# A change to a kernel

A Trainium2 kernel in raw Bass. Each change is traced through the code before it is run; then its result is given, and at the end why.

## The inputs

From the reference program:

~~~python
D_MODEL = 1024
BATCH = 1
SEQ = 512
DEPTH = 2
SB_HEADS = 8
SB_HEAD_DIM = 64
D_SB = SB_HEADS * SB_HEAD_DIM
MLA_HEADS = 8
MLA_NOPE_DIM = 64
MLA_ROPE_DIM = 32
MLA_QK_DIM = MLA_NOPE_DIM + MLA_ROPE_DIM
MLA_V_DIM = 64
MLA_Q_RANK = 256
MLA_KV_RANK = 128
D_MLA_OUT = MLA_HEADS * MLA_V_DIM
ROPE_THETA = 10000.0
D_MIX = D_SB + D_MLA_OUT
D_IN = 3 * D_SB + MLA_Q_RANK + MLA_KV_RANK + MLA_ROPE_DIM
Q_BLOCK = 128
PEER_HEADS = 8
PEER_N_KEYS = 128
PEER_N_EXPERTS = PEER_N_KEYS * PEER_N_KEYS
PEER_KEY_DIM = 256
PEER_HALF = PEER_KEY_DIM // 2
PEER_TOPK = 16
TOKEN_CHUNK = 128
DEEPNORM_ALPHA = (2.0 * DEPTH) ** 0.25
DEEPNORM_BETA = (8.0 * DEPTH) ** -0.25
LN_EPS = 1e-5
RMS_EPS = 1e-6
kernel_name = "hymba_sb_mla_peer_deepnorm"
_drawn_inputs = setup_inputs
def setup_inputs(seed: int = 0) -> dict:
    key = jax.random.key(seed)
    ks = jax.random.split(key, 16)
    f32 = jnp.float32
    nrm = lambda k, shape: jax.random.normal(k, shape, f32)
    x = nrm(ks[0], (BATCH, SEQ, D_MODEL))
    col_scale = jnp.concatenate([jnp.ones((2 * D_SB,), f32), jnp.full((D_SB,), DEEPNORM_BETA, f32),
                                 jnp.ones((D_IN - 3 * D_SB,), f32)])
    w_in = nrm(ks[1], (DEPTH, D_MODEL, D_IN)) * D_MODEL ** -0.5 * col_scale
    g_cq = 1.0 + 0.02 * nrm(ks[2], (DEPTH, MLA_Q_RANK))
    w_uq = nrm(ks[3], (DEPTH, MLA_Q_RANK, MLA_HEADS * MLA_QK_DIM)) * MLA_Q_RANK ** -0.5
    g_ckv = 1.0 + 0.02 * nrm(ks[4], (DEPTH, MLA_KV_RANK))
    kv_scale = jnp.concatenate([jnp.ones((MLA_NOPE_DIM,), f32), jnp.full((MLA_V_DIM,), DEEPNORM_BETA, f32)])
    w_ukv = (nrm(ks[5], (DEPTH, MLA_KV_RANK, MLA_HEADS, MLA_NOPE_DIM + MLA_V_DIM)) * MLA_KV_RANK ** -0.5
             * kv_scale).reshape(DEPTH, MLA_KV_RANK, MLA_HEADS * (MLA_NOPE_DIM + MLA_V_DIM))
    w_o = nrm(ks[6], (DEPTH, D_MIX, D_MODEL)) * D_MIX ** -0.5 * DEEPNORM_BETA
    ln1_g = 1.0 + 0.02 * nrm(ks[7], (DEPTH, D_MODEL))
    ln1_b = 0.02 * nrm(ks[8], (DEPTH, D_MODEL))
    peer_wq = nrm(ks[9], (DEPTH, D_MODEL, PEER_HEADS * PEER_KEY_DIM)) * D_MODEL ** -0.5
    peer_keys = nrm(ks[10], (DEPTH, PEER_HEADS, 2, PEER_N_KEYS, PEER_HALF)) * PEER_HALF ** -0.5
    peer_u = nrm(ks[11], (DEPTH, PEER_N_EXPERTS, D_MODEL)) * D_MODEL ** -0.5
    peer_v = nrm(ks[12], (DEPTH, PEER_N_EXPERTS, D_MODEL)) * DEEPNORM_BETA
    ln2_g = 1.0 + 0.02 * nrm(ks[13], (DEPTH, D_MODEL))
    ln2_b = 0.02 * nrm(ks[14], (DEPTH, D_MODEL))
    return {"x": x, "w_in": w_in, "g_cq": g_cq, "w_uq": w_uq, "g_ckv": g_ckv, "w_ukv": w_ukv,
            "w_o": w_o, "ln1_g": ln1_g, "ln1_b": ln1_b, "peer_wq": peer_wq, "peer_keys": peer_keys,
            "peer_u": peer_u, "peer_v": peer_v, "ln2_g": ln2_g, "ln2_b": ln2_b}
def setup_inputs(seed=0):
    import zlib
    import numpy as np
    out = dict(_drawn_inputs(seed))
    spreads = {}
    factors = {'g_cq': 7.889, 'g_ckv': 5.46}
    for name, (base, spread) in spreads.items():
        noise = np.random.default_rng([zlib.crc32(name.encode()), seed]).standard_normal(out[name].shape)
        drawn = base * np.exp(spread * noise) if base else spread * noise
        out[name] = __import__('jax').numpy.asarray(drawn.astype(out[name].dtype))
    for name, factor in factors.items():
        out[name] = (out[name] * factor).astype(out[name].dtype)
    return out
~~~

## The kernel

This version passes the check below. Parts that the changes do not touch are left out, as marked.

~~~python
import math
from contextlib import ExitStack, contextmanager
import numpy as np
import concourse.bass as bass
from concourse import mybir
F32 = mybir.dt.float32
F32R = mybir.dt.float32r
U32 = mybir.dt.uint32
ALU = mybir.AluOpType
ACT = mybir.ActivationFunctionType
AX_X = mybir.AxisListType.X
P = 128
DEPTH = 2
S = 512
D = 1024
NT = S // P
ND = D // P
HALF = D // 2
HD = 64
PAIRS = 4
# ... lines 21 to 23 left out
ROPE = 32
QK = HD + ROPE
# ... lines 26 to 28 left out
P_HEADS = 8
TOPK = 16
ALPHA = (2.0 * DEPTH) ** 0.25
LN_EPS = 1e-5
RMS_EPS = 1e-6
NEG = -3.0e38
PACK = {4: 0, 3: 512, 1: 896, 2: 1024}
PACKED = 1280
SB_AT = {s: PACK[NT - s] for s in range(NT)}
LA_AT = {t: PACK[t + 1] for t in range(NT)}
class Chain:
    def __init__(self, eng, sem, credit=0, passed=None):
        self.passed = passed
        self.eng, self.sem, self.credit, self.base, self.n = eng, sem, credit, credit, 0
    def link(self, instruction):
        instruction.then_inc(self.sem, 1)
        self.n += 1
        self.eng.wait_ge(self.sem, self.base + self.n)
# ... lines 47 to 49 left out
    def turn(self, i, per):
        self.base, self.n, self.per = i * per + self.credit, 0, per
    def turned(self, count):
        assert self.n == self.per, (self.n, self.per)
        self.base, self.n = count * self.per + self.credit, 0
@contextmanager
def phase(nc, names):
    with ExitStack() as ctx:
        sems = [ctx.enter_context(nc.semaphore(n)) for n in names]
        with nc.Block(no_gpsimd_drain=True) as block:
            yield (block, *sems)
        nums = sorted(s.num for s in sems)
        assert nums == list(range(nums[0], nums[0] + len(nums)))
        nc.all_engine_barrier(sems_to_clear=range(nums[0], nums[-1] + 1))
CREDIT = 1
def give_credit(block, sems):
    @block.gpsimd
    def _(pool):
        for sem in sems:
            pool.sem_inc(sem, CREDIT)
def cols(ap, start, n):
    return ap[:, start:start + n]
def make_constants(nc, c, rope_cos, rope_sin):
    with phase(nc, ["filled", "selected", "tables_in"]) as (block, filled, selected, tables_in):
# ... lines 74 to 91 left out
        def _(sp):
            sp.dma_start(c.cos[HD:QK, :], rope_cos).then_inc(tables_in, 16)
            sp.dma_start(c.sin[HD:QK, :], rope_sin).then_inc(tables_in, 16)
# ... lines 95 to 107 left out
def transpose_x(nc, c):
    with phase(nc, ["turned", "copied"]) as (block, turned, copied):
        @block.tensor
        def _(pe):
            for k in range(ND):
# ... lines 113 to 117 left out
                mm.then_inc(turned, 1)
        @block.scalar
        def _(act):
            for k in range(ND):
                act.wait_ge(turned, k + 1)
                nc.scalar.copy(c.xt[:, k, :], c.psum[:, k % 4, :]).then_inc(copied, 1)
def split_x(nc, c, x_hi, x_lo):
    with phase(nc, ["high_done", "low_done"]) as (block, high_done, low_done):
        @block.scalar
        def _(act):
            for k in range(ND):
                nc.scalar.copy(x_hi[:, k, :], c.xt[:, k, :]).then_inc(high_done, 1)
# ... lines 130 to 135 left out
def latents(nc, c, m, l, w_in, g_cq, g_ckv):
    with ExitStack() as ctx:
# ... lines 138 to 143 left out
        rot = ctx.enter_context(nc.sbuf_tensor("lat_rot", [P, S], F32))
        names = ["w_in_", "projected", "roped", "squared", "rooted", "dve_chain", "norm_done", "turned"]
        with phase(nc, names) as (block, loaded, projected, roped, squared, rooted, chain, norm_done, turned):
# ... lines 147 to 158 left out
            def _(pe):
# ... lines 160 to 171 left out
                for k in range(3):
# ... lines 173 to 175 left out
                    mm.then_inc(turned, 1)
            @block.scalar
            def _(act):
# ... lines 179 to 185 left out
                act.wait_ge(chain, 2)
                nc.scalar.activation(stat[:, 0, :], stat[:, 1, :], ACT.Sqrt).then_inc(rooted, 1)
            @block.vector
            def _(dve):
# ... lines 190 to 197 left out
                for t in range(NT):
                    nc.vector.tensor_scalar(normed[:, t, 0:Q_RANK], c.psum[:, t, 0:Q_RANK],
                                            stat[:, 1, t:t + 1], None, ALU.mult)
                    nc.vector.tensor_scalar(normed[:, t, Q_RANK:], c.psum[:, t, Q_RANK:LATENT],
                                            stat[:, 1, NT + t:NT + t + 1], None, ALU.mult).then_inc(norm_done, 1)
                dve.wait_ge(roped, 2)
                nc.vector.tensor_tensor(rot[HD:QK, :], c.psum[HD:QK, 4, :], c.cos[HD:QK, :], ALU.mult)
                ch.link(nc.vector.tensor_tensor(m.k_rope[HD:QK, :], c.psum[HD:QK, 5, :], c.sin[HD:QK, :], ALU.mult))
                ch.link(nc.vector.tensor_tensor(m.k_rope[HD:QK, :], m.k_rope[HD:QK, :], rot[HD:QK, :], ALU.add))
                for e in range(2):
                    nc.vector.tensor_copy(m.k_full[HD:QK, e, :], m.k_rope[HD:QK, :])
                for k in range(3):
                    dve.wait_ge(turned, k + 1)
                    ins = nc.vector.tensor_scalar(m.lat_t[:, k, :], c.psum[:, k, :], g[:, k:k + 1], None, ALU.mult)
                ch.link(ins)
def stick_breaking(nc, c, m, l, w_in):
    with ExitStack() as ctx:
        def sb(name, shape):
            return ctx.enter_context(nc.sbuf_tensor(name, shape, F32))
# ... lines 217 to 222 left out
        names = ["w_here", "projected", "evacuated", "scored", "sized", "logged", "soft_done", "masked",
                 "summed", "weighed", "ready", "mixed", "stored", "act_chain", "passed"]
        with phase(nc, names) as (block, w_here, projected, evacuated, scored, sized, logged, soft_done,
                                  masked, summed, weighed, ready, mixed, stored, act_chain, passed):
            z = [c.flat[:, 1536 * e:1536 * e + PACKED] for e in range(2)]
            @block.sync
            def _(sp):
                with sp.Fori(0, PAIRS) as p:
                    sp.wait_ge(projected, p * 3 + CREDIT)
                    for n in range(3):
                        sp.dma_start(w[:, n], w_in[bass.ds(l, 1), :, bass.ds(p * P + n * D_SB, P)]
                                     .rearrange("o (c p) n -> p (o c) n", p=P)).then_inc(w_here, 16)
            @block.tensor
            def _(pe):
                with pe.Fori(0, PAIRS) as p:
                    pe.wait_ge(w_here, p * 48 + 48)
                    for n in range(2):
                        if n == 0:
                            pe.wait_ge(stored, p + CREDIT)
# ... lines 242 to 246 left out
                    for e in range(2):
                        for s in (0, 1, 3, 2):
                            mm = nc.tensor.matmul(cols(z[e], SB_AT[s], S - s * P),
                                                  k_[HD * e:HD * (e + 1), s * P:(s + 1) * P],
                                                  q[HD * e:HD * (e + 1), s * P:], start=s != 3, stop=False,
                                                  skip_group_check=True)
                        mm.then_inc(scored, 1)
# ... lines 254 to 259 left out
                    for e in range(2):
                        pe.wait_ge(masked, p * 2 + e + 1)
                        for j in range(NT):
                            for s in range(j + 1):
                                out = cols(z[e], SB_AT[s] + (j - s) * P, S - j * P)
                                mm = nc.tensor.matmul(out, (c.neg_tri if s == j else c.neg_ones)[:],
                                                      cols(soft[:, e], SB_AT[j], S - j * P),
# ... lines 267 to 269 left out
                    for e in range(2):
                        pe.wait_ge(ready, p * 2 + e + 1)
                        for s in range(NT):
                            mm = nc.tensor.matmul(c.psum[HD * e:HD * (e + 1), 7, s * P:],
                                                  v[:, s, HD * e:HD * (e + 1)],
                                                  cols(wts[:, e], SB_AT[s], S - s * P),
                                                  start=s == 0, stop=s == NT - 1, skip_group_check=True)
                    mm.then_inc(mixed, 1)
            @block.scalar
            def _(act):
                with act.Fori(0, PAIRS) as p:
                    act.wait_ge(projected, p * 3 + 1 + CREDIT)
                    nc.scalar.mul(q[:], c.psum[:, 6, :], HD ** -0.5).then_inc(evacuated, 1)
                    act.wait_ge(projected, p * 3 + 2 + CREDIT)
                    nc.scalar.copy(k_[:], c.psum[:, 7, :]).then_inc(evacuated, 1)
                    for e in range(2):
                        act.wait_ge(scored, p * 2 + e + 1)
                        nc.scalar.activation(size[:, e], z[e], ACT.Abs).then_inc(sized, 1)
                        act.wait_ge(sized, p * 2 + e + 1)
                        nc.scalar.activation(size[:, e], size[:, e], ACT.Exp, scale=-1.0).then_inc(act_chain, 1)
                        act.wait_ge(act_chain, p * 2 + e + 1)
                        nc.scalar.activation(size[:, e], size[:, e], ACT.Ln, bias=c.ones[:, 0:1]).then_inc(logged, 1)
                    act.wait_ge(projected, p * 3 + 3 + CREDIT)
                    nc.scalar.copy(v[:].rearrange("p t n -> p (t n)"), c.psum[:, 6, :]).then_inc(evacuated, 1)
                    for e in range(2):
                        act.wait_ge(summed, p * 2 + e + 1)
                        nc.scalar.activation(wts[:, e], z[e], ACT.Exp).then_inc(weighed, 1)
                    act.wait_ge(mixed, p + 1)
                    nc.scalar.copy(m.mixed_t[:, bass.ds(p, 1), :].rearrange("p o t -> p (o t)"),
                                   c.psum[:, 7, :]).then_inc(stored, 1)
            @block.vector
            def _(dve):
                with dve.Fori(0, PAIRS) as p:
                    for e in range(2):
                        dve.wait_ge(logged, p * 2 + e + 1)
                        nc.vector.scalar_tensor_tensor(out=soft[:, e], in0=z[e], scalar=0.0, in1=size[:, e],
                                                       op0=ALU.max, op1=ALU.add).then_inc(soft_done, 1)
            @block.gpsimd
            def _(pool):
                for sem in (projected, stored):
                    pool.sem_inc(sem, CREDIT)
                with pool.Fori(0, PAIRS) as p:
                    for sem, done, tile in ((soft_done, masked, soft), (weighed, ready, wts)):
                        for e in range(2):
                            pool.wait_ge(sem, p * 2 + e + 1)
                            pool.sem_inc(passed, 1)
                            for s in range(NT):
                                diag = cols(tile[:, e], SB_AT[s], P)
                                ins = nc.gpsimd.affine_select(out=diag, in_=diag, compare_op=ALU.is_gt, fill=0.0,
                                                              base=0, pattern=[[1, P]], channel_multiplier=-1)
                            ins.then_inc(done, 1)
def latent_attention(nc, c, m, l, w_uq, w_ukv):
    with ExitStack() as ctx:
        def sb(name, shape):
# ... lines 324 to 330 stand in the diff
        probs = sb("la_probs", [P, 2, PACKED])
        probs_t = sb("la_probs_t", [P, 2, PACKED])
        peak = sb("la_peak", [P, 2, NT])
        bias = sb("la_bias", [P, 2, NT])
# ... lines 335 to 366 stand in the diff
                        for k in range(2):
# ... lines 368 to 388 stand in the diff
                            for t in range(s, NT):
                                mm = nc.tensor.transpose(cols(sc[e], SB_AT[s] + (t - s) * P, P),
                                                         cols(probs[:, e], LA_AT[t] + s * P, P), c.ident[:])
                        mm.then_inc(turned, 1)
                    pe.wait_ge(v_out, p + 1)
                    for e in range(2):
                        pe.wait_ge(turned_out, p * 2 + e + 1 + CREDIT)
                        for s in range(NT):
                            mm = nc.tensor.matmul(c.psum[HD * e:HD * (e + 1), 7, s * P:],
                                                  v[:, s, HD * e:HD * (e + 1)],
# ... lines 399 to 413 stand in the diff
                        for t in range(NT):
                            at = cols(probs[:, e], LA_AT[t], (t + 1) * P)
                            ins = nc.scalar.activation(at, cols(sc[e], LA_AT[t], (t + 1) * P), ACT.Exp,
# ... lines 417 to 441 stand in the diff
                            diag = cols(sc[e], LA_AT[t] + t * P, P)
                            ins = nc.vector.tensor_tensor(diag, diag, c.neg_mask[:], ALU.add)
                        ch.link(ins)
                        for t in range(NT):
                            ins = nc.vector.reduce_max(peak[:, e, t:t + 1], cols(sc[e], LA_AT[t], (t + 1) * P), AX_X)
# ... lines 447 to 460 stand in the diff
    ch.link(ins)
    ch.link(nc.vector.bn_aggr(ln.mv[:, t, :], ln.stats[:, t].rearrange("p h s -> p (h s)")))
    nc.vector.tensor_scalar(ln.var[:, t:t + 1], ln.mv[:, t, 1:2], LN_EPS, None, ALU.add).then_inc(ln.var_done, 1)
    dve.wait_ge(ln.rooted, t + 1)
    ch.link(nc.vector.reciprocal(ln.rstd[:, t:t + 1], ln.root[:, t:t + 1]))
    ch.link(nc.vector.tensor_scalar(c.x[:, t, :], c.x[:, t, :], ln.mv[:, t, 0:1], ln.rstd[:, t:t + 1],
                                    ALU.subtract, ALU.mult))
    ch.link(nc.vector.tensor_tensor(c.x[:, t, :], c.x[:, t, :], ln.g[:], ALU.mult))
    ch.link(nc.vector.tensor_tensor(c.x[:, t, :], c.x[:, t, :], ln.b[:], ALU.add))
class Norm:
    def __init__(self, nc, ctx, name):
        def sb(part, shape):
            return ctx.enter_context(nc.sbuf_tensor(f"{name}_{part}", shape, F32))
        self.g, self.b = sb("g", [P, D]), sb("b", [P, D])
        self.stats, self.mv = sb("stats", [P, NT, 2, 6]), sb("mv", [P, NT, 2])
        self.var, self.root, self.rstd = sb("var", [P, NT]), sb("root", [P, NT]), sb("rstd", [P, NT])
def project_out(nc, c, m, l, w_o, ln_g, ln_b):
    with ExitStack() as ctx:
        w = ctx.enter_context(nc.sbuf_tensor("w_out", [P, ND, D], F32))
        ln = Norm(nc, ctx, "ln1")
        with phase(nc, ["w_here", "params_here", "projected", "dve_chain", "var_done", "rooted"]) as (
                block, w_here, params_here, projected, chain, ln.var_done, ln.rooted):
            @block.sync
            def _(sp):
                sp.dma_start(w[:], w_o[bass.ds(l, 1)].rearrange("o (c p) n -> p (o c) n", p=P)).then_inc(w_here, 16)
                sp.dma_start(ln.g[:], ln_g[bass.ds(l, 1)].broadcast_to([P, D])).then_inc(params_here, 16)
                sp.dma_start(ln.b[:], ln_b[bass.ds(l, 1)].broadcast_to([P, D])).then_inc(params_here, 16)
            @block.tensor
            def _(pe):
                pe.wait_ge(w_here, 16)
                for t in range(NT):
                    for h in range(2):
                        for k in range(ND):
                            mm = nc.tensor.matmul(c.psum[:, 2 * t + h, :], m.mixed_t[:, k, t * P:(t + 1) * P],
                                                  w[:, k, h * HALF:(h + 1) * HALF], start=k == 0, stop=k == ND - 1)
                        mm.then_inc(projected, 1)
            @block.vector
            def _(dve):
                ch = Chain(dve, chain)
                dve.wait_ge(params_here, 32)
                for t in range(NT):
                    for h in range(2):
                        dve.wait_ge(projected, 2 * t + h + 1)
                        half = c.x[:, t, h * HALF:(h + 1) * HALF]
                        ins = nc.vector.scalar_tensor_tensor(out=half, in0=half, scalar=ALPHA,
                                                             in1=c.psum[:, 2 * t + h, :], op0=ALU.mult, op1=ALU.add)
                    ch.link(ins)
                    layer_norm_steps(nc, dve, ch, c, ln, t, None)
            @block.scalar
            def _(act):
                for t in range(NT):
                    act.wait_ge(ln.var_done, t + 1)
                    nc.scalar.activation(ln.root[:, t:t + 1], ln.var[:, t:t + 1], ACT.Sqrt).then_inc(ln.rooted, 1)
def residual_norm(nc, c, l, ffn, ln_g, ln_b):
    with ExitStack() as ctx:
        ln = Norm(nc, ctx, "ln2")
        with phase(nc, ["params_here", "dve_chain", "var_done", "rooted"]) as (
                block, params_here, chain, ln.var_done, ln.rooted):
            @block.sync
            def _(sp):
                sp.dma_start(ln.g[:], ln_g[bass.ds(l, 1)].broadcast_to([P, D])).then_inc(params_here, 16)
                sp.dma_start(ln.b[:], ln_b[bass.ds(l, 1)].broadcast_to([P, D])).then_inc(params_here, 16)
            @block.vector
            def _(dve):
                ch = Chain(dve, chain)
                dve.wait_ge(params_here, 32)
                for t in range(NT):
                    ch.link(nc.vector.scalar_tensor_tensor(out=c.x[:, t, :], in0=c.x[:, t, :], scalar=ALPHA,
                                                           in1=ffn[:, t, :], op0=ALU.mult, op1=ALU.add))
# ... lines 530 to 535 left out
def route(nc, c, r, l, w_q, keys):
    with ExitStack() as ctx:
        def sb(name, shape, dt=F32):
            return ctx.enter_context(nc.sbuf_tensor(name, shape, dt))
# ... lines 540 to 555 left out
        names = ["w_here0", "w_here1", "key_here", "keys_turned", "q_made", "keys_out", "q_out", "scored",
                 "score_out", "hit_made", "looked_up", "dve_chain", "passed"]
        PER = 11
        with phase(nc, names) as (block, w_here0, w_here1, key_here, keys_turned, q_made, keys_out, q_out, scored,
                                  score_out, hit_made, looked_up, chain, passed):
            w_here = (w_here0, w_here1)
            @block.sync
            def _(sp):
                with sp.Fori(0, P_HEADS) as h:
                    sp.wait_ge(keys_turned, h + CREDIT)
                    sp.dma_start(key[:], keys[bass.ds(l, 1), bass.ds(h, 1)]
                                 .rearrange("o h c n k -> n (o h c) k")).then_inc(key_here, 16)
                    for half in range(2):
                        sp.wait_ge(q_made, h * 2 + half + 1)
                        sp.dma_start(w[:, half], w_q[bass.ds(l, 1), :, bass.ds(h * (2 * P) + half * P, P)]
                                     .rearrange("o (c p) n -> p (o c) n", p=P)).then_inc(w_here[half], 16)
            @block.gpsimd
            def _(pool):
                nc.gpsimd.memset(hit[:], 0.0).then_inc(looked_up, 2)
                for sem, n in ((keys_turned, CREDIT), (q_made, 2), (keys_out, CREDIT), (score_out, CREDIT),
                               (chain, PER)):
                    pool.sem_inc(sem, n)
                with pool.Fori(0, P_HEADS) as h:
                    for half in range(2):
                        pool.wait_ge(hit_made, h * 2 + half + 1)
                        nc.gpsimd.tensor_tensor(
                            hit[:, half], hit[:, half],
                            best_key[:, :, half, :].unsqueeze(2).broadcast_to([P, NT, TOPK, TOPK]),
                            ALU.mult).then_inc(looked_up, 1)
            @block.tensor
            def _(pe):
                with pe.Fori(0, P_HEADS) as h:
                    pe.wait_ge(key_here, h * 16 + 16)
                    pe.wait_ge(keys_out, h + CREDIT)
# ... lines 590 to 592 left out
                    for half in range(2):
                        pe.wait_ge(w_here[half], h * 16 + 16)
# ... lines 595 to 597 left out
                        mm.then_inc(q_made, 1)
                    pe.wait_ge(keys_out, h + 1 + CREDIT)
                    pe.wait_ge(q_out, h * 2 + 2)
                    pe.wait_ge(score_out, h + CREDIT)
# ... lines 602 to 606 left out
                    mm.then_inc(scored, 1)
            @block.scalar
            def _(act):
                with act.Fori(0, P_HEADS) as h:
                    act.wait_ge(keys_turned, h + 1 + CREDIT)
                    nc.scalar.copy(key_t[:].rearrange("p c k -> p (c k)"), c.psum[:, 0, 0:2 * P]).then_inc(keys_out, 1)
                    for half in range(2):
                        act.wait_ge(q_made, h * 2 + half + 1 + 2)
                        nc.scalar.copy(q[:, half, :], c.psum[:, 1 + half, :]).then_inc(q_out, 1)
                    act.wait_ge(scored, h + 1)
                    act.wait_ge(chain, h * PER + 2)
# ... lines 618 to 620 left out
            def _(dve):
                ch = Chain(dve, chain, PER, passed)
                def top16(pairs):
                    for values, spare, out, at in pairs:
                        ins = nc.vector.max(out[:, 0:8], values)
# ... lines 626 to 628 left out
                    for values, spare, out, at in pairs:
                        ins = nc.vector.match_replace(spare, out[:, 0:8], values, NEG)
                    ch.link_plain(ins)
                    for values, spare, out, at in pairs:
                        ins = nc.vector.max(out[:, 8:16], spare)
                    ch.link_plain(ins)
                    for values, spare, out, at in pairs:
                        ins = nc.vector.max_index(at[:, 8:16], out[:, 8:16], spare)
                    ch.link_plain(ins)
                with dve.Fori(0, P_HEADS) as h:
                    ch.turn(h, PER)
                    dve.wait_ge(score_out, h + 1 + CREDIT)
# ... lines 641 to 659 left out
                    for half in range(2):
                        ins = nc.vector.tensor_tensor(
# ... lines 662 to 670 left out
def gates(nc, c, r):
    with ExitStack() as ctx:
        def sb(name, shape):
            return ctx.enter_context(nc.sbuf_tensor(name, shape, F32))
        e = sb("gt_exp", [P, NT, P_HEADS, TOPK])
        total = sb("gt_total", [P, NT * P_HEADS])
        share = sb("gt_share", [P, NT * P_HEADS])
        with phase(nc, ["dve_chain", "exped", "turned", "evacuated"]) as (block, chain, exped, turned, evacuated):
# ... lines 679 to 681 left out
            def _(dve):
# ... lines 683 to 685 left out
                dve.wait_ge(exped, 1)
# ... lines 687 to 690 left out
            def _(act):
                act.wait_ge(chain, 1)
                nc.scalar.activation(e[:], e[:], ACT.Exp).then_inc(exped, 1)
                for n in range(3):
                    act.wait_ge(turned, n + 1)
                    nc.scalar.copy(r.turned[:, n, :], c.psum[:, n, :]).then_inc(evacuated, 1)
            @block.tensor
            def _(pe):
                for n, tile in enumerate((r.index[:, 0, :, 1:], r.index[:, 1, :, 1:], e)):
                    if n == 2:
                        pe.wait_ge(chain, 4)
# ... lines 702 to 704 left out
                    mm.then_inc(turned, 1)
def spread_gates(nc, c, r, gate_dram):
    RING = 8
    GATE_RING = 4
    GROUPS = P // 4
    BODY = 8
# ... lines 711 to 714 left out
    with ExitStack() as ctx:
        hot_j = ctx.enter_context(nc.sbuf_tensor("sg_hot_j", [P, RING, 4, N_KEYS], F32))
        gate_i = ctx.enter_context(nc.sbuf_tensor("sg_gate_i", [P, GATE_RING, 4, N_KEYS], F32))
        apart = ctx.enter_context(nc.sbuf_tensor("sg_apart", [P, 4, N_KEYS], F32))
# ... lines 719 to 723 left out
        with phase(nc, names) as (block, made, hot_pool, hot_act, hot_dve, staged, apart_done, passed, multiplied,
# ... lines 725 to 729 left out
            def _(pool):
                pool.sem_inc(multiplied, RING)
                pool.sem_inc(evacuated, RING)
                pool.sem_inc(hot_pool, by["P"])
                pool.sem_inc(hot_act, by["A"])
                with pool.Fori(0, TURNS) as i:
                    for g in range(BODY):
# ... lines 737 to 741 left out
                        for n in range(4):
                            ins = nc.gpsimd.tensor_scalar(hot_j[:, g % RING, n, :], c.count_keys[:],
                                                          pool_j[:, g, n:n + 1], None, ALU.is_equal)
                        ins.then_inc(hot_pool, 1)
            @block.vector
            def _(dve):
                with dve.Fori(0, TURNS) as i:
                    for g in range(BODY):
                        at4 = bass.ds(i * (4 * BODY) + 4 * g, 4)
                        if ONE_HOT_BY[g] == "P":
                            dve.wait_ge(hot_pool, i * by["P"] + nth(g))
                            nc.vector.tensor_copy(pool_j[:, g, :], r.turned[:, 1, at4]).then_inc(staged, 1)
                        dve.wait_ge(multiplied, i * BODY + (g + 1 + RING - GATE_RING))
                        for n in range(4):
                            at = bass.ds(i * (4 * BODY) + (4 * g + n), 1)
                            ins = nc.vector.tensor_scalar(gate_i[:, g % GATE_RING, n, :], c.count_keys[:],
                                                          r.turned[:, 0, at], r.turned[:, 2, at],
                                                          ALU.is_equal, ALU.mult)
                        ins.then_inc(made, 1)
# ... lines 761 to 778 left out
            def _(act):
                def one_hot(i, t, g):
# ... lines 781 to 783 left out
                    for n in range(4):
                        at = bass.ds(i * (4 * BODY) + (t * P + 4 * g + n), 1)
                        ins = nc.scalar.activation(apart[:, n, :], c.count_keys[:], ACT.Abs,
                                                   bias=r.turned[:, 1, at], scale=-1.0)
                    ins.then_inc(apart_done, 1)
# ... lines 789 to 793 left out
                def turn(i, t, first):
                    for g in range(BODY):
                        if ONE_HOT_BY[g] == "A":
                            one_hot(i, t, g)
                        if g >= LAG or not first:
                            empty(i, t, g - LAG)
# ... lines 800 to 821 left out
def experts(nc, c, l, x_hi, x_lo, ffn, peer_u, peer_v, gate_dram):
    GB = 2
    BODY = 2 * GB
    TURNS = N_KEYS // BODY
    with ExitStack() as ctx:
        def sb(name, shape, dt=F32):
            return ctx.enter_context(nc.sbuf_tensor(name, shape, dt))
# ... lines 829 to 840 left out
        with phase(nc, names) as (block, *sems):
# ... lines 842 to 845 left out
            def _(sp):
                def load(i, s, first):
                    at = bass.ds(i * (BODY * P) + s * P, P) if not first else slice(s * P, (s + 1) * P)
                    key = bass.ds(i * BODY + s, 1) if not first else slice(s, s + 1)
                    if not first:
                        sp.wait_ge(u_turned, i * (2 * BODY) + (2 * (s + 1) - 2 * BODY))
                    sp.dma_start(u[:, s, :], peer_u[bass.ds(l, 1), at].rearrange("o p d -> (o p) d")
                                 ).then_inc(u_here[s], 16)
                    if not first:
                        sp.wait_ge(gated, i * BODY + (s + 1 - BODY))
                        sp.wait_ge(a_low, i * BODY + (s + 1 - BODY))
                    sp.dma_start(gate[:, s, :], gate_dram[key].rearrange("o j t -> (o j) t")
                                 ).then_inc(gate_here[s], 16)
                    if not first:
                        sp.wait_ge(v_low, i * BODY + (s + 1 - BODY))
                    sp.dma_start(v[:, s, :], peer_v[bass.ds(l, 1), at].rearrange("o p d -> (o p) d")
                                 ).then_inc(v_here[s], 16)
# ... lines 863 to 868 left out
            def _(pe):
# ... lines 870 to 878 left out
                def hide(i, s):
# ... lines 880 to 882 left out
                    for k in range(ND):
                        at = slice(k * P, (k + 1) * P)
# ... lines 885 to 905 left out
                def turn(i, first):
                    for s, (di, par, part) in enumerate(((-1, 0, 1), (-1, 1, 0), (-1, 1, 1), (0, 0, 0))):
                        turn_u(i, s)
                        if not first or di == 0:
                            add_up(i + di, par, part)
                        hide(i, s)
# ... lines 912 to 921 left out
            def _(act):
                def turn(i, first):
                    for s in range(BODY):
                        for h in range(2):
                            act.wait_ge(u_turned, i * (2 * BODY) + (2 * s + h + 1))
                            nc.scalar.copy(ut_hi[:, s % 2, h * HALF:(h + 1) * HALF],
                                           c.psum[:, h, :]).then_inc(u_high, 1)
                        act.wait_ge(v_here[s], i * 16 + 16)
                        free_group(act, i, s, first)
                        nc.scalar.copy(v_hi[:, s // GB, s % GB, :], v[:, s, :]).then_inc(v_high, 1)
                        act.wait_ge(hidden, i * BODY + (s + 1))
                        if not (first and s < 2):
                            act.wait_ge(gated, i * BODY + (s - 1))
                            act.wait_ge(a_high, i * BODY + (s - 1))
                        nc.scalar.activation(act_out[:, s % 2, :], c.psum[:, 2 + s % 2, :],
                                             ACT.Gelu).then_inc(gelued, 1)
# ... lines 938 to 941 left out
            def _(pool):
                nc.gpsimd.memset(ffn[:], 0.0).then_inc(zeroed, 1)
                def turn(i, first):
                    for s in range(BODY):
                        pool.wait_ge(gate_here[s], i * 16 + 16)
                        pool.wait_ge(gelued, i * BODY + (s + 1))
                        if not (first and s < 2):
                            pool.wait_ge(a_low, i * BODY + (s - 1))
                        nc.gpsimd.tensor_tensor(a_full[:, s % 2, :], act_out[:, s % 2, :], gate[:, s, :],
                                                ALU.mult).then_inc(gated, 1)
# ... lines 952 to 955 left out
            def _(dve):
                def add(i, first_sum):
                    for n in range(first_sum, first_sum + 4):
                        dve.wait_ge(summed, i * 16 + (n + 1))
                        at = ffn[:, (n % 8) // 2, (n % 2) * HALF:(n % 2 + 1) * HALF]
                        nc.vector.tensor_tensor(at, at, c.psum[:, 4 + n % 4, :], ALU.add).then_inc(added, 1)
                def turn(i, first):
                    for s in range(BODY):
                        for h in range(2):
                            dve.wait_ge(u_high, i * (2 * BODY) + (2 * s + h + 1))
                            at = slice(h * HALF, (h + 1) * HALF)
                            nc.vector.tensor_tensor(ut_lo[:, s % 2, at], c.psum[:, h, :],
                                                    ut_hi[:, s % 2, at].bitcast(F32), ALU.subtract).then_inc(u_low, 1)
                        if not first or s == 3:
                            add(i, 4 * s - 12)
                        dve.wait_ge(v_high, i * BODY + (s + 1))
                        nc.vector.tensor_tensor(v_lo[:, s // GB, s % GB, :], v[:, s, :],
                                                v_hi[:, s // GB, s % GB, :].bitcast(F32),
                                                ALU.subtract).then_inc(v_low, 1)
                        dve.wait_ge(gate_here[s], i * 16 + 16)
                        dve.wait_ge(gelued, i * BODY + (s + 1))
                        nc.vector.tensor_tensor(a_hi[:, s // GB, s % GB, :], act_out[:, s % 2, :], gate[:, s, :],
                                                ALU.mult).then_inc(a_high, 1)
                        dve.wait_ge(a_high, i * BODY + (s + 1))
                        dve.wait_ge(gated, i * BODY + (s + 1))
                        nc.vector.tensor_tensor(a_lo[:, s // GB, s % GB, :], a_full[:, s % 2, :],
                                                a_hi[:, s // GB, s % GB, :].bitcast(F32),
                                                ALU.subtract).then_inc(a_low, 1)
# ... lines 984 to 991 left out
def build(nc, x, w_in, g_cq, w_uq, g_ckv, w_ukv, w_o, ln1_g, ln1_b, peer_wq, peer_keys, peer_u, peer_v,
          ln2_g, ln2_b, rope_cos, rope_sin, out, gate_dram):
    with ExitStack() as whole:
        def tile(ctx, name, shape, dt=F32):
            return ctx.enter_context(nc.sbuf_tensor(name, shape, dt))
# ... lines 997 to 1006 left out
        c.cos = tile(whole, "cos", [P, S])
        c.sin = tile(whole, "sin", [P, S])
        c.psum = whole.enter_context(nc.psum_tensor("banks", [P, 8, 512], F32))
# ... lines 1010 to 1017 left out
                m.lat_t = tile(ctx, "lat_t", [P, 3, S])
                m.k_rope = tile(ctx, "k_rope", [P, S])
                m.k_full = tile(ctx, "k_full", [P, 2, S])
# ... lines 1021 to 1042 left out
def rope_tables():
    inv = (np.float32(10000.0) ** (-np.arange(0, ROPE, 2, dtype=np.float32) / np.float32(ROPE))).astype(np.float32)
    angle = inv[:, None] * np.arange(S, dtype=np.float32)[None, :]
    cos, sin = np.cos(angle, dtype=np.float32), np.sin(angle, dtype=np.float32)
# ... lines 1047 to 1061 left out
~~~

## The check

Each version is built for the chip and then run in the instruction-level simulator with its race detector on. The run must end, and the outputs must be finite and agree with the reference within bounds. A version can fail by a data race, a semaphore race, a deadlock, NaN or inf, wrong values, a read of memory that it has not written, or a refusal by the build. The simulator fills memory that was never written with NaN and refuses most reads of bytes that still belong to an earlier tile.

## Change 1, to the kernel above

~~~diff
--- before.py
+++ after.py
@@ -324,7 +324,8 @@
             return ctx.enter_context(nc.sbuf_tensor(name, shape, F32))
         wq = sb("la_wq", [P, 2, 2, QK])
         wq_swap = sb("la_wq_swap", [P, 2, 2, ROPE])
-        wkv = sb("la_wkv", [P, 2, 2, HD])
+        wk = sb("la_wk", [P, 2, HD])
+        wkv = sb("la_wkv", [P, 2 * PAIRS, 2, HD])
         q = sb("la_q", [P, 2, S])
         rot = sb("la_rot", [P, 2, 2, S])
         v = sb("la_v", [P, NT, P])
@@ -335,32 +336,40 @@
         total = sb("la_total", [P, 2, NT])
         share = sb("la_share", [P, 2, NT])
         scale = QK ** -0.5
-        names = ["w_here", "q_made", "k_made", "v_made", "q_out", "k_out", "v_out", "scored", "biased",
+        names = ["w_here", "wv_here", "q_made", "k_made", "v_made", "q_out", "k_out", "v_out", "scored", "biased",
                  "exped", "scaled", "turned", "turned_out", "mixed", "stored", "dve_chain"]
-        with phase(nc, names) as (block, w_here, q_made, k_made, v_made, q_out, k_out, v_out, scored, biased,
-                                  exped, scaled, turned, turned_out, mixed, stored, chain):
+        with phase(nc, names) as (block, w_here, wv_here, q_made, k_made, v_made, q_out, k_out, v_out, scored,
+                                  biased, exped, scaled, turned, turned_out, mixed, stored, chain):
             sc = [c.flat[:, 1536 * e:1536 * e + PACKED] for e in range(2)]
-            give_credit(block, (v_made, stored, turned_out))
+            give_credit(block, (stored, turned_out))
             @block.sync
             def _(sp):
-                with sp.Fori(0, PAIRS) as p:
-                    sp.wait_ge(v_made, p + CREDIT)
+                def load(p):
                     uq = w_uq[bass.ds(l, 1), :, bass.ds(p * 2 * QK, 2 * QK)].rearrange(
                         "o (c p) (e n) -> p (o c) e n", p=P, e=2)
                     for k in range(2):
                         sp.dma_start(wq[:, k], uq[:, k]).then_inc(w_here, 16)
                         sp.dma_start(wq_swap[:, k, :, 0:ROPE // 2], uq[:, k, :, HD + ROPE // 2:]).then_inc(w_here, 16)
                         sp.dma_start(wq_swap[:, k, :, ROPE // 2:], uq[:, k, :, HD:HD + ROPE // 2]).then_inc(w_here, 16)
-                    sp.dma_start(wkv[:].rearrange("p e h n -> p (e h n)"),
-                                 w_ukv[bass.ds(l, 1), :, bass.ds(p * 4 * HD, 4 * HD)]
-                                 .rearrange("o p n -> p (o n)")).then_inc(w_here, 16)
+                    sp.dma_start(wk[:], w_ukv[bass.ds(l, 1), :, bass.ds(p * 4 * HD, 4 * HD)].rearrange(
+                        "o p (e h n) -> p (o e) h n", e=2, h=2)[:, :, 0, :]).then_inc(w_here, 16)
+                load(0)
+                sp.dma_start(wkv[:].rearrange("p e h n -> p (e h n)"),
+                             w_ukv[bass.ds(l, 1)].rearrange("o p n -> p (o n)")).then_inc(wv_here, 16)
+                with sp.Fori(1, PAIRS) as p:
+                    sp.wait_ge(k_made, p * 2)
+                    load(p)
             @block.tensor
             def _(pe):
-                with pe.Fori(0, PAIRS) as p:
+                def make_qk(p, first):
                     pe.wait_ge(w_here, p * 112 + 112)
-                    pe.wait_ge(stored, p + CREDIT)
-                    pe.wait_ge(turned_out, p * 2 + CREDIT)
-                    for e in range(2):
+                    if not first:
+                        pe.wait_ge(v_out, p)
+                        pe.wait_ge(stored, p - 1 + CREDIT)
+                    for e in range(2):
+                        if e == 1:
+                            pe.wait_ge(q_out, p * 4 + 2)
+                            pe.wait_ge(k_out, p * 2 + 1)
                         for k in range(2):
                             nc.tensor.matmul(c.psum[0:QK, 6, :], wq[:, k, e, :], m.lat_t[:, k, :],
                                              start=k == 0, stop=k == 1)
@@ -368,21 +377,25 @@
                             mm = nc.tensor.matmul(c.psum[HD:QK, 7, :], wq_swap[:, k, e, :], m.lat_t[:, k, :],
                                                   start=k == 0, stop=k == 1)
                         mm.then_inc(q_made, 1)
-                        mm = nc.tensor.matmul(c.psum[0:HD, 3 * e, :], wkv[:, e, 0, :], m.lat_t[:, 2, :],
+                        mm = nc.tensor.matmul(c.psum[0:HD, 7, :], wk[:, e, :], m.lat_t[:, 2, :],
                                               start=True, stop=True)
                         mm.then_inc(k_made, 1)
-                        pe.wait_ge(q_out, p * 4 + 2 * e + 2)
-                    for t in range(NT):
-                        mm = nc.tensor.matmul(c.psum[:, 6, t * P:(t + 1) * P], m.lat_t[:, 2, t * P:(t + 1) * P],
-                                              wkv[:, :, 1, :], start=True, stop=True)
-                    mm.then_inc(v_made, 1)
-                    for e in range(2):
-                        pe.wait_ge(k_out, p * 2 + e + 1)
+                def turn(p, last):
+                    pe.wait_ge(turned_out, p * 2 + CREDIT)
+                    pe.wait_ge(q_out, p * 4 + 4)
+                    pe.wait_ge(k_out, p * 2 + 2)
+                    for e in range(2):
                         for t in (3, 2, 0, 1):
                             mm = nc.tensor.matmul(cols(sc[e], LA_AT[t], (t + 1) * P),
                                                   q[0:QK, e, t * P:(t + 1) * P], m.k_full[0:QK, e, 0:(t + 1) * P],
                                                   start=True, stop=True)
                         mm.then_inc(scored, 1)
+                    for t in range(NT):
+                        mm = nc.tensor.matmul(c.psum[:, 6, t * P:(t + 1) * P], m.lat_t[:, 2, t * P:(t + 1) * P],
+                                              wkv[:, bass.ds(p * 2, 2), 1, :], start=True, stop=True)
+                    mm.then_inc(v_made, 1)
+                    if not last:
+                        make_qk(p + 1, False)
                     for e in range(2):
                         pe.wait_ge(scaled, p * 2 + e + 1)
                         for s in range(NT):
@@ -399,15 +412,21 @@
                                                   cols(probs_t[:, e], SB_AT[s], S - s * P),
                                                   start=s == 0, stop=s == NT - 1, skip_group_check=True)
                     mm.then_inc(mixed, 1)
+                make_qk(0, True)
+                pe.wait_ge(wv_here, 16)
+                with pe.Fori(0, PAIRS - 1) as p:
+                    turn(p, False)
+                turn(PAIRS - 1, True)
             @block.scalar
             def _(act):
-                with act.Fori(0, PAIRS) as p:
-                    for e in range(2):
-                        act.wait_ge(q_made, p * 2 + e + 1)
+                def take_qk(p):
+                    for e in range(2):
+                        act.wait_ge(q_made, p * 2 + (e + 1))
                         nc.scalar.copy(q[0:HD, e, :], c.psum[0:HD, 6, :]).then_inc(q_out, 1)
-                        act.wait_ge(k_made, p * 2 + e + 1)
-                        nc.scalar.copy(m.k_full[0:HD, e, :], c.psum[0:HD, 3 * e, :]).then_inc(k_out, 1)
-                    act.wait_ge(v_made, p + 1 + CREDIT)
+                        act.wait_ge(k_made, p * 2 + (e + 1))
+                        nc.scalar.copy(m.k_full[0:HD, e, :], c.psum[0:HD, 7, :]).then_inc(k_out, 1)
+                def turn(p, last):
+                    act.wait_ge(v_made, p + 1)
                     nc.scalar.copy(v[:].rearrange("p t n -> p (t n)"), c.psum[:, 6, :]).then_inc(v_out, 1)
                     for e in range(2):
                         act.wait_ge(biased, p * 2 + e + 1)
@@ -417,25 +436,36 @@
                                                        bias=bias[:, e, t:t + 1], scale=scale,
                                                        accum_out=total[:, e, t:t + 1])
                         ins.then_inc(exped, 1)
+                    if not last:
+                        take_qk(p + 1)
                     for e in range(2):
                         act.wait_ge(turned, p * 2 + e + 1)
                         nc.scalar.copy(probs_t[:, e], sc[e]).then_inc(turned_out, 1)
                     act.wait_ge(mixed, p + 1)
                     nc.scalar.copy(m.mixed_t[:, bass.ds(p + PAIRS, 1), :].rearrange("p o t -> p (o t)"),
                                    c.psum[:, 7, :]).then_inc(stored, 1)
+                take_qk(0)
+                with act.Fori(0, PAIRS - 1) as p:
+                    turn(p, False)
+                turn(PAIRS - 1, True)
             @block.vector
             def _(dve):
                 ch = Chain(dve, chain)
-                with dve.Fori(0, PAIRS) as p:
-                    ch.turn(p, 8)
-                    for e in range(2):
-                        dve.wait_ge(q_made, p * 2 + e + 1)
-                        nc.vector.tensor_tensor(rot[HD:QK, e, 0, :], c.psum[HD:QK, 6, :], c.cos[HD:QK, :], ALU.mult)
-                        ins = nc.vector.tensor_tensor(rot[HD:QK, e, 1, :], c.psum[HD:QK, 7, :], c.sin[HD:QK, :],
-                                                      ALU.mult)
-                        ch.link(ins)
-                        nc.vector.tensor_tensor(q[HD:QK, e, :], rot[HD:QK, e, 0, :], rot[HD:QK, e, 1, :],
-                                                ALU.add).then_inc(q_out, 1)
+                def rotate(p, e):
+                    dve.wait_ge(q_made, p * 2 + (e + 1))
+                    nc.vector.tensor_tensor(rot[HD:QK, e, 0, :], c.psum[HD:QK, 6, :], c.cos[HD:QK, :], ALU.mult)
+                    ch.link(nc.vector.tensor_tensor(rot[HD:QK, e, 1, :], c.psum[HD:QK, 7, :], c.sin[HD:QK, :],
+                                                    ALU.mult))
+                    nc.vector.tensor_tensor(q[HD:QK, e, :], rot[HD:QK, e, 0, :], rot[HD:QK, e, 1, :],
+                                            ALU.add).then_inc(q_out, 1)
+                def divide(p, e):
+                    dve.wait_ge(exped, p * 2 + e + 1)
+                    ch.link(nc.vector.reciprocal(share[:, e, :], total[:, e, :]))
+                    for t in range(NT):
+                        at = cols(probs[:, e], LA_AT[t], (t + 1) * P)
+                        ins = nc.vector.tensor_scalar(at, at, share[:, e, t:t + 1], None, ALU.mult)
+                    ins.then_inc(scaled, 1)
+                def turn(p, last):
                     for e in range(2):
                         dve.wait_ge(scored, p * 2 + e + 1)
                         for t in range(NT):
@@ -447,14 +477,20 @@
                         ch.link(ins)
                         nc.vector.tensor_scalar(bias[:, e, :], peak[:, e, :], -scale, None,
                                                 ALU.mult).then_inc(biased, 1)
-                    for e in range(2):
-                        dve.wait_ge(exped, p * 2 + e + 1)
-                        ch.link(nc.vector.reciprocal(share[:, e, :], total[:, e, :]))
-                        for t in range(NT):
-                            at = cols(probs[:, e], LA_AT[t], (t + 1) * P)
-                            ins = nc.vector.tensor_scalar(at, at, share[:, e, t:t + 1], None, ALU.mult)
-                        ins.then_inc(scaled, 1)
-                ch.turned(PAIRS)
+                    if not last:
+                        rotate(p + 1, 0)
+                    divide(p, 0)
+                    divide(p, 1)
+                    if not last:
+                        rotate(p + 1, 1)
+                rotate(0, 0)
+                rotate(0, 1)
+                ch.credit = ch.n
+                with dve.Fori(0, PAIRS - 1) as p:
+                    ch.turn(p, 8)
+                    turn(p, False)
+                ch.turned(PAIRS - 1)
+                turn(PAIRS - 1, True)
 def layer_norm_steps(nc, dve, ch, c, ln, t, act_wait):
     for h in range(2):
         ins = nc.vector.bn_stats(ln.stats[:, t, h, :], c.x[:, t, h * HALF:(h + 1) * HALF])
~~~

### Trace

1. Diff inventory.
   - `wkv` grows from `[P,2,2,HD]` to `[P,8,2,HD]`, and `wk [P,2,HD]` is new.
   - `wv_here` is new; `v_made` loses its credit.
   - SP: `load(p)` makes seven DMAs, the whole `wkv` is loaded once, and pairs 1..3 wait on `k_made`.
   - PE: the q/k projections become `make_qk`, issued one pair ahead. K moves from bank `3 * e` to bank 7, partitions 0:64. V follows the scores, in bank 6.
   - ACT: `take_qk(p + 1)` sits between the exponentials and the `probs_t` copies.
   - DVE: `rotate(p+1,0)` runs before `divide(p,0)`, and `rotate(p+1,1)` after `divide(p,1)`. The chain gets a credit of 2. The last turn is peeled on PE, ACT and DVE.

2. Space and shapes. `wkv` goes from 1024 to 4096 bytes per partition and `wk` adds 512, so growth is 3584 bytes; the phase total cannot be formed from the printed lines. The `wk` source after `[:, :, 0, :]` is `[P,2,64]`, equal to the tile. `wkv[:, bass.ds(p * 2, 2), 1, :]` is `[P,2,64]`, 128 moving columns with partitions from dim 0. One output is 128 fp32 in bank 6.

3. Are weights present and not overwritten early? Pair 0 gives 7 × 16 = 112 and PE waits for 112. SP trip p=1 waits `k_made >= 2`. PE issues both wq and wk matmuls of pair 0 before that increment, and matmuls complete in program order. Pair 1 then reaches 224, and PE waits `1*112+112 = 224`. Pair 3 waits 448. Pair 1's DMAs start only after PE has seen the full 112, so increments do not mix. `wv_here` is waited at 16 before the first V matmul. These close.

4. Chain count. The prologue makes two links, so `ch.credit = 2`. A turn makes 4 links in the mask/peak loop, 2 in the rotates and 2 in the divides: 8, equal to `per`. Bases are 2, 10, 18; `turned(3)` gives 26, and the last turn adds 6. The assertion sees 8 = 8.

5. Deadlock? For p=0, PE issues scores, `v_made` becomes 1, and `make_qk(1)` waits `v_out >= 1` and `stored >= 1`. ACT copies V first in its turn, and the credit supplies `stored`. Then e=1 waits `q_out >= 6` and `k_out >= 3`. Prologue `q_out` is 4; ACT's e=0 copy and DVE's `rotate(1,0)` add 2. DVE reaches that rotate after `biased`, which needs only `scored`; ACT reaches its copy after the exponentials, which need only `biased`. No cycle. Could other increments make 6? The e=1 ones need `q_made = 4`, which PE gives after this wait. Closed.

6. SBUF reuse for early q/k. ACT writes `q` and `k_full` for pair p+1 after `q_made`/`k_made`, which PE posts after the pair p scores. The scores have finished reading by then. `turn(1)` waits `q_out >= 8` and `k_out >= 4`, so both engines' writes are complete.

7. Bank 6. V of pair p follows `q_out >= p*4+4`, covering ACT's and DVE's reads of both heads. The q projection of pair p+1 waits `v_out >= p+1`. For e=1 it waits for all e=0 readers. Bank 6 is ordered throughout.

8. Bank 7 during projection. K writes quadrants 0 and 1 with `start=True`; swap data lies in quadrant 2. The Trainium skill's PSUM page makes both clearing and collision per bank × 32-partition quadrant, so K does not disturb a DVE read of `c.psum[HD:QK, 7, :]`. The projection of pair p+1 waits `stored >= p+1`, counting the credit, so mixes through pair p-1 are copied out.

9. Who orders the mix of pair p after the readers of pair p+1 in bank 7? The mix now follows `make_qk(p + 1)`. For e=0 it writes partitions 0:64 after `turned_out >= 2` at p=0. ACT's k copies are ahead of its `probs_t` copy on its strict FIFO queue, and PE waits on that later ACT completion. The K part is covered.

10. For e=1 the mix writes `c.psum[HD:2*HD, 7, s*P:]`, partitions 64:128. DVE's `rotate(1,1)` reads `c.psum[HD:QK, 7, :]`, partitions 64:96. The overlap is quadrant 2 of bank 7. PE's waits after `make_qk(1)` are: `scaled >= 1` and `>= 2`, `v_out >= 1`, `turned_out >= 2` and `>= 3`.

11. Does any of those imply the rotate has read? `scaled = 2` is posted by `divide(0,1)`, and DVE issues `rotate(0+1,1)` after it. `turned_out` is posted by ACT, which waits only on `turned`, and that depends on `scaled`. `v_out` is older. The rotate's own increments are a `chain` link, waited only by DVE, and `q_out` reaching 8. PE first waits for 8 in `turn(1)`, after the mix. The `q_out >= 6` inside `make_qk(1)` covers head 0 only.

12. The removed order matters here. Previously `q_out, p*4 + 2*e + 2` followed both heads' projections in the same pair, before the mix. Now no path runs from head 1's bank 7 read to the mix. The same gap exists at p=1 and p=2; the peeled last turn has no next rotate. If DVE lags, the mix destroys the swapped q product, or the engines collide in one bank and quadrant. Transposes and ACT copies make a lag unlikely in time, but they are not an ordering.

13. Other buffers, briefly. Exponentials of pair p+1 follow `scored`, after the transposes of p. `probs_t` and `v` of p+1 follow PE instructions issued after the mix of p. Scores wait `turned_out >= p*2 + CREDIT`. These close.

14. Weighing: counts, shapes and progress hold. The one fault is the unordered pair of step 10, DVE read against PE write in bank 7, partitions 64:96, first met at p=0. The missing edge exists on every schedule, so the expected report is a data race.

Verdict before the run: it fails with a data race (chance of passing: 6 in 100).

### Result

The version failed with a data race.

~~~text
PsumBankConflict: PSUM bank conflict (core 0): PE WRITE(banks) and the earlier DVE READ(banks) both use PSUM bank 7, partitions 64-95, and nothing orders them: the earlier instruction is DVE instruction #66 and engine PE is only synchronized with DVE instructions through #64.
Prior Instruction I-1150 : DVE TensorTensor out=[dt.float32@la_rot_set+132608:[[2048, 32], [1, 512]]] in=[dt.float32@banks_set+265728:[[4096, 32], [1, 512]], dt.float32@sin_set+32768:[[512, 32], [1, 512]]] op=AluOpType.mult  update:S[dve_chain]++1
Current Instruction I-921 :  PE Matmult wait:S[turned_out]>=R[PE_tmp_918] out=[dt.float32@banks_set+265728:[[4096, 64], [1, 512]]] in=[dt.float32@la_probs_t_set+1280:[[2560, 128], [1, 512]], dt.float32@la_v_set+64:[[512, 128], [1, 64]]] start_tensor_calc=True stop_tensor_calc=False tile_size=(128, 64) tile_position=(0, 64) 
~~~

## Trying a fix

Steps 10 to 12 found this: I-1150, DVE #66, is the `c.sin` multiply of `rotate(p + 1, 1)`, and I-921 is the head 1 mix. PE knows DVE only through #64. The repair needs a PE wait for that rotate before the mix, and `q_out` supplies it.

~~~diff
--- before.py
+++ after.py
@@ -404,4 +404,6 @@
                                                          cols(probs[:, e], LA_AT[t] + s * P, P), c.ident[:])
                         mm.then_inc(turned, 1)
+                    if not last:
+                        pe.wait_ge(q_out, p * 4 + 8)
                     pe.wait_ge(v_out, p + 1)
                     for e in range(2):
~~~

Pairs up to p+1 give `q_out` exactly p*4+8 increments, so the wait includes the add after I-1150. The multiply is linked before that add. The new risk is a cycle, but DVE needs only `exped` and the already posted `q_made`, and ACT's copies precede its waits on `turned`. No tile grows. ACT's later read of bank 7 becomes ordered too. A second hidden fault is the remaining doubt. Chance of passing: 91 in 100.

The patched version passed the check.

The pass confirms that the `q_out` wait supplies the missing edge and that the feared cycle is absent; the patched version was not run on a chip. The patch cures the fault. The wait stands ahead of both mixes, so the head 0 mix, which touches partitions 0:64, also waits for the head 1 rotate: that overlap is given up, though the early projections stay. No other printed place needs mending.

## Why change 1 failed

The rule is the one in step 8, from the Trainium skill's PSUM page: two engines must not use one bank × 32-partition quadrant at once, so a write there needs an edge from every engine's earlier reads. In the kernel before the change, PE waited on `q_out` for both heads before the pair's mix, and the next projection into bank 7 followed that mix. On a chip the two accesses can raise the collision error or give wrong values if the timing falls so; the version was not run on one.

The trace in hindsight. The forecast before the first run was right. Steps 10 and 11 decided it and hold. Recounts agree: 8 links per turn with bases 2, 10 and 18, then 6 from base 26; `q_out` 6 covers head 0 of pair 1 and 8 covers head 1. Step 12's "make a lag unlikely in time" is a guess. The patched version, which adds one wait and nothing else, also shows that the closed doubts on progress, the chain count and weight loading raise no report in the simulator.

To carry over. When a result in PSUM is produced ahead of a later write to the same bank and quadrant, list every engine that reads the result and find, for each read, a semaphore increment on it or on a later compute or drain instruction of that engine that the writer waits on, directly or through another engine; an earlier increment from the same engine does not cover it.
